# A change to a kernel

A Trainium2 kernel in Tile. Each change is traced through the code before it is run; then its result is given, and at the end why.

## The inputs

From the reference program:

~~~python
D_MODEL = 1024
BATCH = 1
SEQ = 1024
DEPTH = 1
D_PLE = 256
M_HEADS = 4
M_HEAD_DIM = 128
M_WIDTH = M_HEADS * M_HEAD_DIM
M_CONV = 5
M_CHUNK = 64
N_GATE = 4 * M_HEADS
A_HEADS = 8
A_KV_HEADS = 2
A_HEAD_DIM = 64
A_WIDTH = A_HEADS * A_HEAD_DIM
A_KV_WIDTH = A_KV_HEADS * A_HEAD_DIM
A_GROUP = A_HEADS // A_KV_HEADS
WINDOW = 128
A_BLOCK = 128
MIX_WIDTH = M_WIDTH + A_WIDTH
IN_WIDTH = 4 * M_WIDTH + N_GATE + A_WIDTH + 2 * A_KV_WIDTH
D_FF = ((-(-8 * D_MODEL // 3) + 255) // 256) * 256
ALPHA = (2 * DEPTH) ** 0.25
BETA = (8 * DEPTH) ** -0.25
LN_EPS = 1e-5
MH_EPS = 1e-6
kernel_name = "hybrid_mlstm_swa_deepnorm_encoder"
_first_inputs = setup_inputs
_narrow_inputs = setup_inputs
~~~

The reference program's inputs, by name, type and shape:

~~~text
x: float32 [1, 1024, 1024]
p: float32 [1, 1, 1024, 256]
w_in: float32 [1, 1024, 2832]
b_gate: float32 [1, 16]
conv_w: float32 [1, 5, 1024]
conv_b: float32 [1, 1024]
mlstm_norm_g: float32 [1, 512]
attn_sink: float32 [1, 8]
w_out: float32 [1, 1024, 1024]
ln1_g: float32 [1, 1024]
ln1_b: float32 [1, 1024]
w_ffn_in: float32 [1, 1024, 5632]
w_ffn_out: float32 [1, 2816, 1024]
ln2_g: float32 [1, 1024]
ln2_b: float32 [1, 1024]
w_ple_gate: float32 [1, 1024, 1024]
w_ple_proj: float32 [1, 256, 1024]
~~~

## The kernel

This version passes the check below. Parts that the changes do not touch are left out, as marked.

~~~python
from contextlib import ExitStack
import concourse.bass as bass
import concourse.tile as tile
from concourse import mybir
from concourse._compat import with_exitstack
F32 = mybir.dt.float32
F32R = mybir.dt.float32r
AF = mybir.ActivationFunctionType
ALU = mybir.AluOpType
AX = mybir.AxisListType
PSUM = bass.MemoryType.PSUM
DRAM = bass.MemoryType.DRAM
P = 128
D = 1024
S = 1024
KT = D // P
NT = S // P
MH = 4
AH = 8
FT = 22
ALPHA = 2.0 ** 0.25
LN_EPS = 1e-5
MH_EPS = 1e-6
BIG = 1e30
C0W = 272
RA = (1, 3, 1)
RM = 2.0
NPL = 2
@with_exitstack
def hybrid_layer(
    ctx: ExitStack,
    tc: tile.TileContext,
    xT, xn, pT, wc0, wqk, waq, wv, wo, wout, wffi, wffo, wpg, wpp,
    cols, bgate, sinkr, ln1g, ln1b, ln2g, ln2b, identd, nrd, maskd,
    out,
):
    nc = tc.nc
    pe, act, dve, pool = nc.tensor, nc.scalar, nc.vector, nc.gpsimd
    const = ctx.enter_context(tc.tile_pool(name="const", bufs=1))
    xp = ctx.enter_context(tc.tile_pool(name="xp", bufs=1))
    yp = ctx.enter_context(tc.tile_pool(name="yp", bufs=1))
    wp = ctx.enter_context(tc.tile_pool(name="wp", bufs=1))
    pj = ctx.enter_context(tc.tile_pool(name="pj", bufs=3, space=PSUM))
    dr = ctx.enter_context(tc.tile_pool(name="dr", bufs=1, space=DRAM))
    NX = 16
# ... lines 46 to 49 left out
    def section_sb(name):
        scope_s.close()
        cur["wk"] = scope_s.enter_context(tc.tile_pool(name="wk" + name, bufs=1, reuse_waits="tile"))
    def section_ps(name, psum):
        scope_p.close()
        cur["ps"] = scope_p.enter_context(tc.tile_pool(name="ps" + name, bufs=1, space=PSUM, reuse_waits="tile"))
        cur["psn"] = psum
    def section(name, psum):
        section_sb(name)
        section_ps(name, psum)
    def W(shape, dt, name, bufs=1, tag=None):
        return cur["wk"].tile(shape, dt, name=name, tag=tag or name, bufs=bufs)
    def X(shape, dt, name):
        return xp.tile(shape, dt, name=name, tag="X", bufs=NX)
    def Y(shape, dt, name):
        return yp.tile(shape, dt, name=name, tag="Y", bufs=8)
    def bank(name, tag):
        return cur["ps"].tile([P, 512], F32, name=name, tag=tag, bufs=cur["psn"][tag])
    def pjb(name):
        return pj.tile([P, 512], F32, name=name, tag="pj")
    def flat(t):
        return t.rearrange("p a b -> p (a b)")
    def split(dst_hi, dst_lo, src, eng_lo=None):
        act.copy(dst_hi, src)
        if eng_lo == "halves":
            for c in range(2):
                cs = slice(c * 512, c * 512 + 512)
                pool.tensor_tensor(dst_lo[:, cs], src[:, cs], dst_hi[:, cs].bitcast(F32), ALU.subtract)
            return
        (eng_lo or pool).tensor_tensor(dst_lo, src, dst_hi.bitcast(F32), ALU.subtract)
    def load_w(src, shape, name, eng_lo=None, raw=None):
        if raw is None:
            raw = wp.tile([P] + shape, F32, name="raw_" + name, tag="raw", bufs=2)
        nc.sync.dma_start(raw, src)
        hi = wp.tile([P] + shape, F32R, name="hi_" + name, tag="whi", bufs=4)
        lo = wp.tile([P] + shape, F32R, name="lo_" + name, tag="wlo", bufs=4)
        f = flat if len(shape) == 2 else (lambda t: t)
        split(f(hi), f(lo), f(raw), eng_lo)
        return hi, lo
    last = {}
    def mm3(o, ah, al, bh, bl, start, stop, goes_on=False):
        pe.matmul(o, ah, bh, start=start, stop=False, skip_group_check=goes_on)
        pe.matmul(o, ah, bl, start=False, stop=False, skip_group_check=goes_on)
        last["mm"] = pe.matmul(o, al, bh, start=False, stop=stop, skip_group_check=goes_on)
    fillers, running, done = [], [], set()
    def until(name):
        while name not in done:
            fill(1)
    def fill(n):
# ... lines 99 to 114 left out
    def fillr():
        owed[0] += RM
        fill(int(owed[0]))
        owed[0] -= int(owed[0])
    def drain(n=0):
        while len(fillers) + len(running) > n:
            fill(1)
    def filler(load, body):
        st = {}
        def once():
            if "w" not in st:
                st["w"] = load()
        return {"load": once, "body": lambda: body(st["w"])}
    def proj_T(src, name, evac):
        def body(w):
            wh, wl = w
            for hf in range(2):
                o = pjb("pj_" + name)
                for kt in range(KT):
                    kp, j = divmod(kt, 2)
                    mm3(o, wh[:, kt, :], wl[:, kt, :], xh[kp, hf][:, j, :], xl[kp, hf][:, j, :], kt == 0, kt == KT - 1)
                    yield 1
                evac(o, hf)
            done.add(name)
        return filler(lambda: load_w(src, [8, P], name), body)
    section("S", {"c": 5})
    one_c = const.tile([P, 1], F32, name="one_c")
# ... lines 142 to 144 left out
    c0_cuts = [(0, 2), (2, 5), (5, 8)]
    def load_x(kp, hf, eng_lo, halves=False):
        raw = W([P, 2, 512], F32, f"xraw{kp}{hf}", 11, "xraw")
        h = X([P, 2, 512], F32R, f"xh{kp}{hf}")
# ... lines 149 to 154 left out
        def half(j):
            nc.sync.dma_start(raw[:, j, :], xT[kp, hf][:, j, :])
            split(h[:, j, :], l[:, j, :], raw[:, j, :], eng_lo)
        return half
    def load_c0(i):
        a, b = c0_cuts[i]
        raw = W([P, b - a, C0W], F32, f"c0raw{i}", 11, "xraw")
# ... lines 162 to 164 left out
        hi = wp.tile([P, b - a, C0W], F32R, name="hi_c00", tag="whi", bufs=4)
        lo = wp.tile([P, b - a, C0W], F32R, name="lo_c00", tag="wlo", bufs=4)
        c0.append((hi, lo))
        def part(j):
            nc.sync.dma_start(raw[:, j, :], wc0[:, j, :])
            split(hi[:, j, :], lo[:, j, :], raw[:, j, :], dve)
        return part
    def c0_at(kt):
        for i, (a, b) in enumerate(c0_cuts):
            if a <= kt < b:
                return c0[i][0][:, kt - a, :], c0[i][1][:, kt - a, :]
    def xs(kt, t):
        hf, tt = divmod(t, 4)
        kp, j = divmod(kt, 2)
        s = slice(tt * P, (tt + 1) * P)
        return xh[kp, hf][:, j, s], xl[kp, hf][:, j, s]
    first = [load_c0(0)] + [load_x(0, hf, dve, True) for hf in range(2)]
    for j in range(2):
        for piece in first:
# ... lines 184 to 192 left out
    ident = const.tile([P, P], F32, name="ident")
    nc.sync.dma_start(ident, identd)
    bg = const.tile([P, 16], F32, name="bg")
    nc.sync.dma_start(bg, bgate.to_broadcast([P, 16]))
    colt = const.tile([P, 8, 8], F32, name="colt")
    nc.sync.dma_start(colt, cols)
    snk = const.tile([P, 4, 2], F32, name="snk")
    nc.sync.dma_start(snk.rearrange("p a b -> p (a b)"), sinkr.to_broadcast([P, 8]))
    mhalf = const.tile([P, 4], F32, name="mhalf")
    dve.memset(mhalf, -0.5)
    nsnk = const.tile([P, 4, 2], F32, name="nsnk")
# ... lines 204 to 206 left out
        def evac(o, hf):
            if hf == 0:
                q2[j] = [Y([P, S], F32R, f"q2_{j}_{i}") for i in range(2)]
                biasd[j] = W([P, 2, 384], F32, "bias", 1)
                for i in range(2):
                    dve.tensor_scalar(biasd[j][:, i, :], nr, float(2.0 ** -(j + 4 * i + 1)), None, ALU.mult)
            cs = slice(hf * 512, hf * 512 + 512)
            for i in range(2):
                src = o[i * 64:i * 64 + 64, :]
                act.activation(q2[j][i][0:64, cs], src, AF.Copy, scale=0.125)
                dve.scalar_tensor_tensor(q2[j][i][64:128, cs], src, 0.125, q2[j][i][0:64, cs].bitcast(F32), ALU.mult, ALU.subtract)
        return proj_T(waq[j], f"aq{j}", evac)
    qk = {}
    def qk_tile(ct):
        def evac(o, hf):
            if hf == 0:
                pre = qk["pre", ct] = prep.tile([P, S + 4], F32, name="pre", tag="pre")
# ... lines 224 to 238 left out
    for kt in range(KT):
# ... lines 240 to 246 left out
    prep = scope_c.enter_context(tc.tile_pool(name="prep", bufs=1, reuse_waits="tile"))
# ... lines 248 to 252 left out
    GI = W([P, 2, MH, NT], F32, "GI")
    GF = W([P, 2, MH, NT], F32, "GF")
# ... lines 255 to 265 left out
    for hf in range(2):
# ... lines 267 to 327 left out
    mc = gB[:G64, 280:284]
# ... lines 329 to 335 left out
    mwd = dr.tile([2, MH, NT, 2, P], F32, name="mwd")
# ... lines 337 to 347 left out
    gcol = const.tile([P, 4, 64], F32, name="gcol")
# ... lines 349 to 352 left out
    mixa = dr.tile([2, 2, 2, P, S], F32, name="mixa")
    vd = dr.tile([NT, P, 512], F32, name="vd")
    vu = []
    for kp in range(4):
        raw = wp.tile([P, 2, 512], F32, name=f"vraw{kp}", tag="raw", bufs=2)
# ... lines 358 to 360 left out
    def v_tile(t):
        def body(w):
            o = pjb("pn_v")
            for kt in range(KT):
                ah, al = xs(kt, t)
                kp, j = divmod(kt, 2)
                mm3(o, ah, al, vu[kp][0][:, j, :], vu[kp][1][:, j, :], kt == 0, kt == KT - 1)
                yield 1
            vo = W([P, 512], F32, "vo", 1)
            act.copy(vo, o)
            nc.sync.dma_start(vd[t], vo)
        return filler(lambda: None, body)
    ed, etd, opd = {}, {}, {}
    def span(n):
        k0, k1 = max(0, n - 1), min(NT, n + 2)
        return k0, k1, (k1 - k0) * P
    def scores(j, n):
        until(f"aq{j}")
        k0, k1, L = span(n)
# ... lines 380 to 400 left out
        k0, k1, L = span(n)
# ... lines 402 to 413 left out
        k0, k1, L = span(n)
# ... lines 415 to 447 left out
    def o_tile(h):
        def evac(o, hf):
            if hf == 0:
                sod[h] = Y([P, S], F32, f"so{h}")
            act.activation(sod[h][:, hf * 512:hf * 512 + 512], o, AF.Sigmoid)
        return proj_T(wo[h], f"o{h}", evac)
    hsd = {}
    def mlstm_head(h):
# ... lines 456 to 463 left out
        for hf in range(2):
# ... lines 465 to 497 left out
        for hf in range(2):
# ... lines 499 to 520 left out
            for cc in range(4):
# ... lines 522 to 524 left out
                for d in range(2):
                    no_c = c == (0, 7)[d]
                    o = nd[:, d * 129:d * 129 + 129]
                    pe.matmul(o, pw[d][:, cc, :], va, start=True, stop=no_c)
                    if not no_c:
                        pe.matmul(o, qw[d][:, cc, :], Cs[d][:, c, :], start=False, stop=True)
                ndv = nd[:, 0:258].rearrange("p (d e) -> p d e", e=129)
                den = W([P, 2, 2], F32, "den", 4)
                dve.tensor_copy(den[:, 0, :], ndv[:, :, 128])
                dve.scalar_tensor_tensor(den[:, 1, :], den[:, 0, :], -1.0, den[:, 0, :], ALU.mult, ALU.max)
                dve.tensor_tensor(den[:, 1, :], den[:, 1, :], cFL.rearrange("p (d x) -> p d x", d=2)[:, :, h * 8 + c], ALU.max)
                dve.reciprocal(den[:, 1, :], den[:, 1, :])
                act.activation(hs[:, cc, :], ndv[:, 0, 0:128], AF.Copy, scale=den[:, 1, 0:1])
                dve.scalar_tensor_tensor(hs[:, cc, :], ndv[:, 1, 0:128], den[:, 1, 1:2], hs[:, cc, :], ALU.mult, ALU.add)
                dve.bn_stats(bs[:, cc, :], hs[:, cc, :])
                dve.bn_aggr(mv[:, cc, :], bs[:, cc, :])
                fillr()
            rs = W([P, 4], F32, "rs", 2)
            dve.tensor_scalar(rs, mv[:, :, 1], MH_EPS, None, ALU.add)
            pool.tensor_tensor(rs, rs, mhalf, ALU.pow)
            for cc in range(4):
                dve.tensor_scalar(hs[:, cc, :], hs[:, cc, :], mv[:, cc, 0:1], rs[:, cc:cc + 1], ALU.subtract, ALU.mult)
            hsd[h, hf] = hs
    def gated(h):
        until(f"o{h}")
        so = sod[h]
        for hf in range(2):
            hs = hsd[h, hf]
            tr = bank("tr", "ma")
            for cc in range(4):
                pe.transpose(tr[:, cc * P:(cc + 1) * P], hs[:, cc, :], ident)
            ss = so[:, hf * 512:hf * 512 + 512]
            dve.scalar_tensor_tensor(ss, tr, colt[:, h, 6:7], ss, ALU.mult, ALU.mult)
            fillr()
    def finish(h, hf):
        hp, hj = divmod(h, 2)
        if hj == 0:
            mh[hp, hf] = X([P, 2, 512], F32R, f"mh{hp}{hf}")
            ml[hp, hf] = X([P, 2, 512], F32R, f"ml{hp}{hf}")
        split(mh[hp, hf][:, hj, :], ml[hp, hf][:, hj, :], sod[h][:, hf * 512:hf * 512 + 512], dve)
    ya = [None] * NT
    stat, x1h, x1l = {}, {}, {}
    def out_proj(t, nh, kps, u, first):
        hf, tt = divmod(t, 4)
        s = slice(tt * P, (tt + 1) * P)
        o = pjb("yo")
        for kp in kps:
            for j in range(2):
                mm3(o, mh[kp, hf][:, j, s], ml[kp, hf][:, j, s], u[nh, kp][0][:, j, :], u[nh, kp][1][:, j, :],
                    kp == kps[0] and j == 0, kp == kps[1] and j == 1)
                yield 1
        ys = ya[t][:, nh * 512:nh * 512 + 512]
        if first:
            dve.scalar_tensor_tensor(ys, ys, ALPHA, o, ALU.mult, ALU.add)
        else:
            dve.tensor_tensor(ys, ys, o, ALU.add)
            if nh == 0:
                stat[t] = W([P, 2, 6], F32, "st1", 8)
            dve.bn_stats(stat[t][:, nh, :], ys)
    def load_wout(kps, eng):
        return {(nh, kp): load_w(wout[nh, kp], [2, 512], f"wo{nh}{kp}", eng) for nh in range(2) for kp in kps}
    def out_att(u):
        for jp in range(2):
            for hf in range(2):
                mh[2 + jp, hf] = X([P, 2, 512], F32R, f"mh{2 + jp}{hf}")
                ml[2 + jp, hf] = X([P, 2, 512], F32R, f"ml{2 + jp}{hf}")
                for q, dst in enumerate((mh, ml)):
                    nc.sync.dma_start(dst[2 + jp, hf].bitcast(F32), mixa[q, jp, :, :, hf * 512:hf * 512 + 512].rearrange("j p s -> p j s"))
        for nh in range(2):
            for t in range(NT):
                if nh == 0:
                    ya[t] = Y([P, D], F32, f"y{t}")
                    nc.sync.dma_start(ya[t], xn[t])
                yield from out_proj(t, nh, (2, 3), u, True)
    fillers += [qk_tile(2), qk_tile(3), qk_tile(4), qk_tile(5), o_tile(0), qk_tile(6), qk_tile(7), o_tile(1), o_tile(2), o_tile(3),
                filler(lambda: load_wout((2, 3), pool), out_att)]
    for h in range(MH):
        mlstm_head(h)
# ... lines 603 to 605 left out
        for hf in range(2):
            finish(h, hf)
    gated(MH - 1)
    for hf in range(2):
        finish(MH - 1, hf)
    drain()
    scope_s.close()
    scope_c.close()
    section("F", {"xt": 2, "fo": 3})
    def F4(shape, dt, name):
        return W(shape, dt, name, 16, "F4")
    g1a = F4([P, D], F32, "g1a")
    nc.sync.dma_start(g1a, ln1g.to_broadcast([P, D]))
    b1a = F4([P, D], F32, "b1a")
    nc.sync.dma_start(b1a, ln1b.to_broadcast([P, D]))
    def ln1_norm(t):
        y = ya[t]
        mv = W([P, 2], F32, "mv1", 3)
        rs = W([P, 2], F32, "rs1", 3)
        dve.bn_aggr(mv, stat[t])
        dve.tensor_scalar(rs[:, 0:1], mv[:, 1:2], LN_EPS, None, ALU.add)
        pool.tensor_tensor(rs[:, 0:1], rs[:, 0:1], mhalf[:, 0:1], ALU.pow)
        dve.scalar_tensor_tensor(rs[:, 1:2], mv[:, 0:1], -1.0, rs[:, 0:1], ALU.mult, ALU.mult)
        for nh in range(2):
            ys = y[:, nh * 512:nh * 512 + 512]
            act.activation(ys, ys, AF.Identity, scale=rs[:, 0:1], bias=rs[:, 1:2])
            dve.tensor_tensor(ys, ys, g1a[:, nh * 512:nh * 512 + 512], ALU.mult)
            pool.tensor_tensor(ys, ys, b1a[:, nh * 512:nh * 512 + 512], ALU.add)
        nc.sync.dma_start(yd[t], y)
    def ln1_tr(t):
        hf, tt = divmod(t, 4)
        s = slice(tt * P, (tt + 1) * P)
        y = ya[t]
        if tt == 0:
            for kp in range(4):
                x1h[kp, hf] = (F4 if hf == 0 else X)([P, 2, 512], F32R, f"x1h{kp}{hf}")
                x1l[kp, hf] = (F4 if hf == 0 else X)([P, 2, 512], F32R, f"x1l{kp}{hf}")
        for q in range(2):
            tb = bank("x1t", "xt")
            for kk in range(4):
                kt = q * 4 + kk
                pe.transpose(tb[:, kk * P:(kk + 1) * P], y[:, kt * P:(kt + 1) * P], ident)
            for kk2 in range(2):
                kp = q * 2 + kk2
                tv = tb[:, kk2 * 256:kk2 * 256 + 256].rearrange("p (a b) -> p a b", b=P)
                act.copy(x1h[kp, hf][:, :, s], tv)
                dve.tensor_tensor(x1l[kp, hf][:, :, s], tv, x1h[kp, hf][:, :, s].bitcast(F32), ALU.subtract)
    yd = dr.tile([NT, P, D], F32, name="yd")
    u = load_wout((0, 1), dve)
    for t in range(4):
        list(out_proj(t, 0, (0, 1), u, False))
    for t in range(NT):
        list(out_proj(t, 1, (0, 1), u, False))
        if t < 4:
            list(out_proj(t + 4, 0, (0, 1), u, False))
        ln1_norm(t)
        if t >= 1:
            ln1_tr(t - 1)
    NPR = FT // 2
    HB = {1: 0, 2: 1, 7: 2, 6: 3, 5: 4, 4: 5, 3: 6}
    SB = {7: 0, 3: 1, 5: 2, 6: 3}
    hb = [dr.tile([7, P, 2, 512], F32, name=f"hb{q}") for q in range((NPR + 1) // 2)]
    sb = [dr.tile([4, P, 2, 512], F32, name=f"sb{q}") for q in range((NPR + 1) // 2)]
    hy = {}
    def hidden(i):
        r, k = divmod(i, 2)
        if k == 0:
            hy[r] = Y([P, 2, 512], F32, f"ya{r}"), Y([P, 2, 512], F32, f"yb{r}")
        return hy[r][0][:, k, :], hy[r][1][:, 1 - k, :]
    def to_dram(dst, m0, r, src):
        n = src.shape[1]
        nc.sync.dma_start(dst[r // 2][m0:m0 + n, :, r % 2, :].rearrange("m p c -> p m c"), src)
    def hidden_sums(r):
        ta, tb = hy[r]
        b00, b10, b11, b01 = ta[:, 0, :], ta[:, 1, :], tb[:, 0, :], tb[:, 1, :]
        tc_, td = Y([P, 2, 512], F32, f"yc{r}"), Y([P, 2, 512], F32, f"yd{r}")
        for dst, x, y_ in ((tc_[:, 0, :], b01, b11), (tc_[:, 1, :], b00, tc_[:, 0, :]),
                           (td[:, 0, :], b01, b00), (td[:, 1, :], b10, tc_[:, 1, :])):
            dve.tensor_tensor(dst, x, y_, ALU.subtract)
        to_dram(hb, 0, r, ta)
        to_dram(hb, 2, r, tc_)
        to_dram(hb, 4, r, td)
        to_dram(hb, 6, r, tb[:, 0:1, :])
    def weight_sums(r):
        a0, a1 = X([P, 2, 512], F32, f"sa{r}"), X([P, 2, 512], F32, f"sb{r}")
        nc.sync.dma_start(a0, wffo[r, 0])
        nc.sync.dma_start(a1, wffo[r, 1])
        x00, x01, x10, x11 = a0[:, 0, :], a0[:, 1, :], a1[:, 0, :], a1[:, 1, :]
        dve.tensor_tensor(x00, x10, x00, ALU.subtract)
        dve.tensor_tensor(x10, x10, x11, ALU.add)
        dve.tensor_tensor(x11, x00, x11, ALU.add)
        dve.tensor_tensor(x01, x01, x11, ALU.subtract)
        to_dram(sb, 0, r, a0)
        to_dram(sb, 2, r, a1)
    def blk(k, hf):
        return [(x1h[2 * k + q, hf], x1l[2 * k + q, hf]) for q in range(2)]
    def f32(t):
        return t.bitcast(F32)
    def ffn_plain(i, w, hf):
        b = []
        for q in range(2):
            o = pjb("fi")
            for kt in range(KT):
                kp, j = divmod(kt, 2)
                mm3(o, w[q][0][:, kt, :], w[q][1][:, kt, :], x1h[kp, hf][:, j, :], x1l[kp, hf][:, j, :], kt == 0, kt == KT - 1)
            b.append(o)
        g = hd[i][hf]
        act.activation(g, b[0], AF.Silu)
        dve.tensor_tensor(g, g, b[1], ALU.mult)
    def plain_w(i):
        return [load_w(wffi[i, q], [8, P], f"fi{i}{q}", "halves") for q in range(2)]
    def staging(shape, name, tag="raw", bufs=2):
        return wp.tile(shape, F32, name=name, tag=tag, bufs=bufs)
    def diff(new, plus, minus, name, engs, stage):
        r = []
        for q in range(2):
            h, l = new([P, 2, 512], F32R, f"{name}h{q}"), new([P, 2, 512], F32R, f"{name}l{q}")
            t = flat(stage([P, 2, 512], f"{name}s{q}"))
            eng = engs[q]
            eng.tensor_tensor(t, flat(f32(plus[q][0])), flat(f32(minus[q][0])), ALU.subtract)
            eng.tensor_tensor(t, t, flat(f32(plus[q][1])), ALU.add)
            eng.tensor_tensor(t, t, flat(f32(minus[q][1])), ALU.subtract)
            act.copy(flat(h), t)
            dve.tensor_tensor(flat(l), t, flat(f32(h)), ALU.subtract)
            r.append((h, l))
        return r
    def wino_w(i):
        rg = wp.tile([P, 8, P], F32, name=f"rg{i}", tag="raw", bufs=2)
        nc.sync.dma_start(rg, wffi[i, 0])
        ru = wp.tile([P, 8, P], F32, name=f"ru{i}", tag="raw", bufs=2)
        nc.sync.dma_start(ru, wffi[i, 1])
        def pair(k):
            return (wp.tile([P, 8, P], F32R, name=f"a{k}h{i}", tag="whi", bufs=4),
                    wp.tile([P, 8, P], F32R, name=f"a{k}l{i}", tag="wlo", bufs=4))
        lo, up = slice(0, 4), slice(4, 8)
        def tmp(name):
            return W([P, 4, P], F32, f"{name}{i}", 2, "tmp")
        def halves(pr, sl, src):
            split(pr[0][:, sl, :], pr[1][:, sl, :], src, dve)
        p1 = pair(1)
        split(flat(p1[0]), flat(p1[1]), flat(rg), dve)
        s3, s2 = tmp("s3"), tmp("s2")
        (dve if i == NPL else pool).tensor_tensor(s3, ru[:, lo, :], rg[:, lo, :], ALU.subtract)
        (dve if i == NPL else pool).tensor_tensor(s2, s3, ru[:, up, :], ALU.add)
        p4, p2, p3 = pair(4), pair(2), pair(3)
        halves(p4, lo, s3)
        s4 = tmp("s4")
        pool.tensor_tensor(s4, rg[:, up, :], s2, ALU.subtract)
        halves(p2, lo, s2)
        halves(p2, up, s4)
        s1 = tmp("s1")
        pool.tensor_tensor(s1, ru[:, lo, :], ru[:, up, :], ALU.add)
        halves(p3, up, s1)
        halves(p3, lo, ru[:, up, :])
        return (p1, 0), (p1, 4), (p2, 4), (p3, 0), (p3, 4), (p2, 0), (p4, 0)
    us = {}
    def ffn_wino(i, w):
        r, k = divmod(i, 2)
        ha, hb_ = hidden(i)
        if k == 0:
            us[r] = X([P, 2, 512], F32, f"us{r}")
        u = us[r][:, k, :]
        def prod(m, o, first):
            (pr, k0), bb = w[m - 1], bs[m - 1]
            for kt in range(4):
                q, j = divmod(kt, 2)
                mm3(o, pr[0][:, k0 + kt, :], pr[1][:, k0 + kt, :], bb[q][0][:, j, :], bb[q][1][:, j, :],
                    first and kt == 0, kt == 3, not first)
        oa, ob, oc = bank("ma", "w"), pjb("mb"), bank("mc", "w")
        od = pjb("md") if i == NPL else None
        prod(1, oa, True)
        act.copy(ha, oa)
        prod(2, ob, True)
        add(ha, ha, ob)
        act.activation(ha, ha, AF.Silu)
        if od is not None:
            prod(3, od, True)
            prod(5, oc, True)
            act.copy(u, oc)
        prod(6, oa, False)
        act.copy(hb_, oa)
        if od is None:
            prod(5, oc, True)
            act.copy(u, oc)
        prod(7, oa, False)
        add(u, u, oa)
        if od is None:
            prod(3, oc, False)
            add(hb_, hb_, oc)
        else:
            add(hb_, hb_, od)
            add(hb_, hb_, oc)
        act.activation(hb_, hb_, AF.Silu)
        dve.tensor_tensor(hb_, hb_, u, ALU.mult)
        prod(4, oa, False)
        dve.tensor_tensor(ha, ha, oa, ALU.mult)
    def add(dst, x, y_, eng=None):
        (eng or dve).tensor_tensor(dst, x, y_, ALU.add)
    w = [plain_w(i) for i in range(NPL)]
    ln1_tr(7)
    hd = [hidden(i) for i in range(NPL)]
    ffn_plain(0, w[0], 0)
    t1 = diff(X, blk(0, 1), blk(0, 0), "t1", (dve, dve), staging)
    t3 = diff(F4, blk(0, 1), blk(1, 1), "t3", (pool, pool), lambda sh, n: F4(sh, F32, n))
    t2 = diff(X, blk(1, 1), t1, "t2", (dve, dve), lambda sh, n: F4(sh, F32, n))
    t4 = diff(F4, blk(1, 0), t2, "t4", (dve, pool), lambda sh, n: X(sh, F32, n))
    ffn_plain(0, w[0], 1)
    for i in range(1, NPL):
        for hf in (1, 0):
            ffn_plain(i, w[i], hf)
    section_ps("G", {"w": 5})
    b11, b21, b22 = blk(0, 0), blk(1, 0), blk(1, 1)
    bs = [b11, b21, b22, t4, t1, t2, t3]
    hidden_sums(0)
    summed = 0
    for i in range(NPL, FT):
        ffn_wino(i, wino_w(i))
        if i % 2:
            hidden_sums(i // 2)
        while summed < min(NPR, (i - NPL + 1) * 2 // 3):
            weight_sums(summed)
            summed += 1
    ya = []
    for t in range(NT):
        ya.append(Y([P, D], F32, f"x1{t}"))
        nc.sync.dma_start(ya[t], yd[t])
    MORDER = (1, 2, 7, 6, 5, 3, 4)
    AOF = {1: (0, 0), 2: (0, 1), 7: (1, 0), 6: (1, 0), 5: (0, 0), 3: (0, 1), 4: (1, 1)}
    BOF = {1: (0, 0), 2: (1, 0), 7: (0, 1), 6: (0, 1), 5: (0, 0), 3: (1, 1), 4: (1, 0)}
    ASUM = {7: ((1, 0), (1, 0), (0, 0), ALU.subtract), 6: ((1, 0), (1, 0), (1, 1), ALU.add),
            5: ((0, 0), (0, 0), (1, 0), ALU.add), 3: ((0, 1), (0, 1), (1, 0), ALU.subtract)}
    BSUM = {7: ((0, 1), (0, 1), (1, 1), ALU.subtract), 6: ((0, 1), (0, 0), (0, 1), ALU.subtract),
            5: ((0, 0), (1, 1), (0, 1), ALU.subtract), 4: ((1, 0), (1, 0), (0, 1), ALU.subtract)}
    def block_sum(raws, what, u, eng):
        if what is not None:
            (dst, x, y_, op), (r, nj) = what, u
            eng.tensor_tensor(raws[dst][r][:, :nj, :], raws[x][r][:, :nj, :], raws[y_][r][:, :nj, :], op)
    def piece(new, raw, nj, name, eng):
        h, l = new(name)
        act.copy(h[:, :nj, :], raw[:, :nj, :])
        eng.tensor_tensor(l[:, :nj, :], raw[:, :nj, :], f32(h[:, :nj, :]), ALU.subtract)
        return h, l
    def wpair(name):
        return [wp.tile([P, 2, 512], F32R, name=f"{name}{c}", tag=f"w{c}", bufs=4) for c in ("hi", "lo")]
    def fpair(name):
        return [F4([P, 2, 512], F32R, f"{name}{c}") for c in ("hi", "lo")]
    def run(o, units, tts=range(4)):
        for ui, (a, b, nj) in enumerate(units):
            for j in range(nj):
                for tt in tts:
                    s = slice(tt * P, (tt + 1) * P)
                    mm3(o[tt], b[0][:, j, s], b[1][:, j, s], a[0][:, j, :], a[1][:, j, :],
                        ui == 0 and j == 0, ui == len(units) - 1 and j == nj - 1)
    def temps(new, name):
        ts = [new([P, 2, 512], F32, f"{name}{i}") for i in range(2)]
        return [ts[tt // 2][:, tt % 2, :] for tt in range(4)]
    def yv(nh, hf, tt):
        return ya[hf * 4 + tt][:, nh * 512:nh * 512 + 512]
    def load_h(new, src, name, eng):
        a, b = new(name)
        for j in range(2):
            raw = W([P, 512], F32, f"r_{name}{j}", 2, "tmp")
            nc.sync.dma_start(raw, src[:, j, :])
            split(a[:, j, :], b[:, j, :], raw, eng)
        return a, b
    def load_raw(new, src, name):
        t = new([P, 2, 512], F32, name)
        nc.sync.dma_start(t, src)
        return t
    def embed(g, nh, hf, tt):
        act.activation(g, g, AF.Sigmoid)
        o = pjb("plp")
        s = slice(tt * P, (tt + 1) * P)
        for j in range(2):
            mm3(o, pu[hf][0][:, j, s], pu[hf][1][:, j, s], wu[nh][0][:, j, :], wu[nh][1][:, j, :], j == 0, j == 1)
        dve.tensor_tensor(g, g, o, ALU.mult)
        ys = yv(nh, hf, tt)
        dve.scalar_tensor_tensor(ys, ys, ALPHA, g, ALU.mult, ALU.add)
    def tmpg(name):
        return W([P, 512], F32, name, 2, "tmp")
    rawg = {}
    for (nh, k), new in (((0, 0), X), ((0, 1), X), ((1, 0), staging), ((1, 1), F4)):
        rawg[nh, k] = [load_raw((lambda sh, dt, n: staging(sh, n)) if new is staging else new, wpg[nh, 2 * k + q], f"wpg{nh}{k}{q}")
                       for q in range(2)]
    pu, wu = {}, {}
    gs = {}
    for m in MORDER:
        for q in range(2):
            block_sum(rawg, ASUM.get(m), (q, 2), (dve, pool)[q])
        units = [(piece(wpair, rawg[AOF[m]][q], 2, f"g{m}{q}", (dve, pool)[q]), bs[m - 1][q], 2) for q in range(2)]
        o = [bank(f"pg{m}{tt}", "w") for tt in range(4)]
        run(o, units)
        if m == 1:
            gs["c"] = temps(F4, "pc")
        if m == 2:
            wu[0] = load_h(fpair, wpp[0], "wpp0", dve)
            pu[0] = load_h(fpair, pT[0], "p0", dve)
        if m == 7:
            gs["v"] = temps(F4, "pv")
            pu[1] = load_h(fpair, pT[1], "p1", pool)
            wu[1] = load_h(lambda n: [X([P, 2, 512], F32R, f"{n}{c}") for c in ("hi", "lo")], wpp[1], "wpp1", pool)
        cs, vs = gs["c"], gs.get("v")
        for tt in range(4):
            if m == 1:
                act.copy(cs[tt], o[tt])
            elif m == 2:
                e = tmpg("e2")
# ... lines 913 to 924 left out
            elif m == 3:
                add(cs[tt], cs[tt], o[tt])
                embed(cs[tt], 0, 1, tt)
            else:
                add(vs[tt], vs[tt], o[tt])
                embed(vs[tt], 1, 0, tt)
    g2b = staging([P, D], "g2b")
    nc.sync.dma_start(g2b, ln2g.to_broadcast([P, D]))
    b2b = staging([P, D], "b2b")
    nc.sync.dma_start(b2b, ln2b.to_broadcast([P, D]))
    AW = {1: (0, 0), 2: (0, 1), 4: (1, 1)}
    cnt = [0]
    def new_pair(name):
        cnt[0] += 1
        return (wpair if cnt[0] % 3 == 0 else fpair)(name)
    def unit(m, q):
        nj = min(2, NPR - 2 * q)
        xa = X([P, 2, 512], F32, f"fa{m}{q}")
        if m in AW:
            nh, k = AW[m]
            nc.sync.dma_start(xa[:, :nj, :], wffo[2 * q:2 * q + nj, nh, :, k, :].rearrange("r p c -> p r c"))
        else:
            nc.sync.dma_start(xa[:, :nj, :], sb[q][SB[m]][:, :nj, :])
        xb = X([P, 2, 512], F32, f"fb{m}{q}")
        nc.sync.dma_start(xb[:, :nj, :], hb[q][HB[m]][:, :nj, :])
        return piece(new_pair, xa, nj, f"wo{m}{q}", dve), piece(new_pair, xb, nj, f"ho{m}{q}", dve), nj
    def run_out(o, units, first, tts=range(4)):
        for ui, (a, b, nj) in enumerate(units):
            for j in range(nj):
                for tt in tts:
                    s = slice(tt * P, (tt + 1) * P)
                    mm3(o[tt], b[0][:, j, s], b[1][:, j, s], a[0][:, j, :], a[1][:, j, :],
                        first and ui == 0 and j == 0, ui == len(units) - 1 and j == nj - 1, not first)
    def ffn_out():
        for t in range(NT):
            stat[t] = W([P, 2, 6], F32, "st2", 8)
        oa = [bank(f"oa{tt}", "w") for tt in range(4)]
        ob = None
        dst = {1: (0, 0), 2: (0, 0), 6: (0, 1), 5: (1, 1), 7: (1, 1), 3: (0, 1), 4: (1, 0)}
        for m in (1, 2, 6, 5, 7, 3, 4):
            if m in (2, 5):
                ob = [pjb(f"ob{m}{tt}") if tt < 3 else bank(f"ob{m}{tt}", "w") for tt in range(4)]
            o = ob if m in (2, 5, 3) else oa
            units = [unit(m, q) for q in range((NPR + 1) // 2)]
            first = m in (1, 2, 5)
            if m != 4:
                run_out(o, units, first)
            nh, hf = dst[m]
            for tt in range(4):
                if m == 4:
                    run_out(o, units, first, [tt])
                y, t = yv(nh, hf, tt), hf * 4 + tt
                add(y, y, o[tt])
# ... lines 978 to 989 left out
        for nh in range(2):
# ... lines 991 to 1000 left out
    def a(n):
        return np.asarray(inp[n], dtype=np.float32)
# ... lines 1003 to 1014 left out
    def nat(w):
        return w.reshape(4, 2, P, -1, 512).transpose(3, 0, 2, 1, 4)
# ... lines 1017 to 1041 left out
_ORDER = ["xT", "xn", "pT", "wc0", "wqk", "waq", "wv", "wo", "wout", "wffi", "wffo", "wpg", "wpp",
          "cols", "bgate", "sinkr", "ln1g", "ln1b", "ln2g", "ln2b", "identd", "nrd", "maskd"]
def kernel(**inputs):
# ... lines 1045 to 1049 left out
    for name in _ORDER:
        arr = lay[name]
        arrays[f"in_{name}_dram"] = arr
        args.append(nc.dram_tensor(f"in_{name}_dram", arr.shape, F32, kind="ExternalInput").ap())
    args.append(nc.dram_tensor("out_0_dram", (S, D), F32, kind="ExternalOutput").ap())
# ... lines 1055 to 1059 left out
~~~

## The check

Each version is built for the chip and then run in the instruction-level simulator with its race detector on. The run must end, and the outputs must be finite and agree with the reference within bounds. A version can fail by a data race, a semaphore race, a deadlock, NaN or inf, wrong values, a read of memory that it has not written, or a refusal by the build. The simulator fills memory that was never written with NaN and refuses most reads of bytes that still belong to an earlier tile. Tile gives a tile its slot at its first write; tiles of one tag take their slots in the order in which the code first writes them, while other ready work may be reordered; a deadlock over slots is found when the kernel is built.

## Change 1, to the kernel above

~~~diff
--- before.py
+++ after.py
@@ -25,7 +25,6 @@
 C0W = 272
 RA = (1, 3, 1)
 RM = 2.0
-NPL = 2
 @with_exitstack
 def hybrid_layer(
     ctx: ExitStack,
@@ -611,7 +610,7 @@
     drain()
     scope_s.close()
     scope_c.close()
-    section("F", {"xt": 2, "fo": 3})
+    section("F", {"w": 5})
     def F4(shape, dt, name):
         return W(shape, dt, name, 16, "F4")
     g1a = F4([P, D], F32, "g1a")
@@ -632,24 +631,61 @@
             dve.tensor_tensor(ys, ys, g1a[:, nh * 512:nh * 512 + 512], ALU.mult)
             pool.tensor_tensor(ys, ys, b1a[:, nh * 512:nh * 512 + 512], ALU.add)
         nc.sync.dma_start(yd[t], y)
+    def new_block(news, name):
+        return [(new([P, 2, 512], F32R, f"{name}h{q}"), new([P, 2, 512], F32R, f"{name}l{q}")) for q, new in enumerate(news)]
+    def tr_block(src, blk, tt):
+        s = slice(tt * P, (tt + 1) * P)
+        tb = bank("x1t", "w")
+        for kk in range(4):
+            pe.transpose(tb[:, kk * P:(kk + 1) * P], src[:, kk * P:(kk + 1) * P], ident)
+        for q in range(2):
+            tv = tb[:, q * 256:q * 256 + 256].rearrange("p (a b) -> p a b", b=P)
+            act.copy(blk[q][0][:, :, s], tv)
+            dve.tensor_tensor(blk[q][1][:, :, s], tv, blk[q][0][:, :, s].bitcast(F32), ALU.subtract)
+    bx = {}
+    lohi = slice(0, 512), slice(512, 1024)
     def ln1_tr(t):
         hf, tt = divmod(t, 4)
-        s = slice(tt * P, (tt + 1) * P)
-        y = ya[t]
+        if t == 0:
+            bx["b11"], bx["b21"] = new_block((F4, F4), "b11"), new_block((F4, F4), "b21")
+        if t == 4:
+            bx["b22"] = new_block((F4, F4), "b22")
+        if hf == 0:
+            tr_block(ya[t][:, lohi[0]], bx["b11"], tt)
+            tr_block(ya[t][:, lohi[1]], bx["b21"], tt)
+        else:
+            tr_block(ya[t][:, lohi[1]], bx["b22"], tt)
+    def t_sums(tt):
+        y1, y2 = ya[tt], ya[tt + 4]
+        eng = dve if tt == 3 else pool
         if tt == 0:
-            for kp in range(4):
-                x1h[kp, hf] = (F4 if hf == 0 else X)([P, 2, 512], F32R, f"x1h{kp}{hf}")
-                x1l[kp, hf] = (F4 if hf == 0 else X)([P, 2, 512], F32R, f"x1l{kp}{hf}")
-        for q in range(2):
-            tb = bank("x1t", "xt")
-            for kk in range(4):
-                kt = q * 4 + kk
-                pe.transpose(tb[:, kk * P:(kk + 1) * P], y[:, kt * P:(kt + 1) * P], ident)
-            for kk2 in range(2):
-                kp = q * 2 + kk2
-                tv = tb[:, kk2 * 256:kk2 * 256 + 256].rearrange("p (a b) -> p a b", b=P)
-                act.copy(x1h[kp, hf][:, :, s], tv)
-                dve.tensor_tensor(x1l[kp, hf][:, :, s], tv, x1h[kp, hf][:, :, s].bitcast(F32), ALU.subtract)
+            bx["t1"], bx["t3"] = new_block((X, X), "t1"), new_block((X, X), "t3")
+        eng.tensor_tensor(y2[:, lohi[1]], y2[:, lohi[0]], y2[:, lohi[1]], ALU.subtract)
+        eng.tensor_tensor(y2[:, lohi[0]], y2[:, lohi[0]], y1[:, lohi[0]], ALU.subtract)
+        pool.tensor_tensor(y1[:, lohi[0]], y1[:, lohi[0]], y2[:, lohi[1]], ALU.subtract)
+        pool.tensor_tensor(y1[:, lohi[1]], y1[:, lohi[1]], y1[:, lohi[0]], ALU.subtract)
+        tr_block(y2[:, lohi[0]], bx["t1"], tt)
+        tr_block(y2[:, lohi[1]], bx["t3"], tt)
+    def t_sums_late():
+        bx["t2"], bx["t4"] = new_block((X, X), "t2"), new_block((F4, X), "t4")
+        for tt in range(4):
+            tr_block(ya[tt][:, lohi[0]], bx["t2"], tt)
+        for tt in range(4):
+            tr_block(ya[tt][:, lohi[1]], bx["t4"], tt)
+    def wino_w1(i, new):
+        rg, ru = new(f"rg{i}"), new(f"ru{i}")
+        nc.sync.dma_start(rg, wffi[i, 0])
+        nc.sync.dma_start(ru, wffi[i, 1])
+        p1 = w_pair(i, 1)
+        split(flat(p1[0]), flat(p1[1]), flat(rg), dve)
+        return rg, ru, p1
+    def w_pair(i, k):
+        return (wp.tile([P, 8, P], F32R, name=f"a{k}h{i}", tag="whi", bufs=4),
+                wp.tile([P, 8, P], F32R, name=f"a{k}l{i}", tag="wlo", bufs=4))
+    def raw8(name):
+        return wp.tile([P, 8, P], F32, name=name, tag="raw", bufs=2)
+    def raw8f(name):
+        return F4([P, 8, P], F32, name)
     yd = dr.tile([NT, P, D], F32, name="yd")
     u = load_wout((0, 1), dve)
     for t in range(4):
@@ -661,6 +697,12 @@
         ln1_norm(t)
         if t >= 1:
             ln1_tr(t - 1)
+        if t >= 6:
+            t_sums(t - 6)
+        if t == 3:
+            ws = [wino_w1(0, raw8), wino_w1(1, raw8f)]
+    ln1_tr(7)
+    t_sums(2)
     NPR = FT // 2
     HB = {1: 0, 2: 1, 7: 2, 6: 3, 5: 4, 4: 5, 3: 6}
     SB = {7: 0, 3: 1, 5: 2, 6: 3}
@@ -687,7 +729,7 @@
         to_dram(hb, 4, r, td)
         to_dram(hb, 6, r, tb[:, 0:1, :])
     def weight_sums(r):
-        a0, a1 = X([P, 2, 512], F32, f"sa{r}"), X([P, 2, 512], F32, f"sb{r}")
+        a0, a1 = F4([P, 2, 512], F32, f"sa{r}"), F4([P, 2, 512], F32, f"sb{r}")
         nc.sync.dma_start(a0, wffo[r, 0])
         nc.sync.dma_start(a1, wffo[r, 1])
         x00, x01, x10, x11 = a0[:, 0, :], a0[:, 1, :], a1[:, 0, :], a1[:, 1, :]
@@ -697,57 +739,20 @@
         dve.tensor_tensor(x01, x01, x11, ALU.subtract)
         to_dram(sb, 0, r, a0)
         to_dram(sb, 2, r, a1)
-    def blk(k, hf):
-        return [(x1h[2 * k + q, hf], x1l[2 * k + q, hf]) for q in range(2)]
     def f32(t):
         return t.bitcast(F32)
-    def ffn_plain(i, w, hf):
-        b = []
-        for q in range(2):
-            o = pjb("fi")
-            for kt in range(KT):
-                kp, j = divmod(kt, 2)
-                mm3(o, w[q][0][:, kt, :], w[q][1][:, kt, :], x1h[kp, hf][:, j, :], x1l[kp, hf][:, j, :], kt == 0, kt == KT - 1)
-            b.append(o)
-        g = hd[i][hf]
-        act.activation(g, b[0], AF.Silu)
-        dve.tensor_tensor(g, g, b[1], ALU.mult)
-    def plain_w(i):
-        return [load_w(wffi[i, q], [8, P], f"fi{i}{q}", "halves") for q in range(2)]
     def staging(shape, name, tag="raw", bufs=2):
         return wp.tile(shape, F32, name=name, tag=tag, bufs=bufs)
-    def diff(new, plus, minus, name, engs, stage):
-        r = []
-        for q in range(2):
-            h, l = new([P, 2, 512], F32R, f"{name}h{q}"), new([P, 2, 512], F32R, f"{name}l{q}")
-            t = flat(stage([P, 2, 512], f"{name}s{q}"))
-            eng = engs[q]
-            eng.tensor_tensor(t, flat(f32(plus[q][0])), flat(f32(minus[q][0])), ALU.subtract)
-            eng.tensor_tensor(t, t, flat(f32(plus[q][1])), ALU.add)
-            eng.tensor_tensor(t, t, flat(f32(minus[q][1])), ALU.subtract)
-            act.copy(flat(h), t)
-            dve.tensor_tensor(flat(l), t, flat(f32(h)), ALU.subtract)
-            r.append((h, l))
-        return r
-    def wino_w(i):
-        rg = wp.tile([P, 8, P], F32, name=f"rg{i}", tag="raw", bufs=2)
-        nc.sync.dma_start(rg, wffi[i, 0])
-        ru = wp.tile([P, 8, P], F32, name=f"ru{i}", tag="raw", bufs=2)
-        nc.sync.dma_start(ru, wffi[i, 1])
-        def pair(k):
-            return (wp.tile([P, 8, P], F32R, name=f"a{k}h{i}", tag="whi", bufs=4),
-                    wp.tile([P, 8, P], F32R, name=f"a{k}l{i}", tag="wlo", bufs=4))
+    def wino_w2(i, rg, ru, p1):
         lo, up = slice(0, 4), slice(4, 8)
         def tmp(name):
             return W([P, 4, P], F32, f"{name}{i}", 2, "tmp")
         def halves(pr, sl, src):
             split(pr[0][:, sl, :], pr[1][:, sl, :], src, dve)
-        p1 = pair(1)
-        split(flat(p1[0]), flat(p1[1]), flat(rg), dve)
         s3, s2 = tmp("s3"), tmp("s2")
-        (dve if i == NPL else pool).tensor_tensor(s3, ru[:, lo, :], rg[:, lo, :], ALU.subtract)
-        (dve if i == NPL else pool).tensor_tensor(s2, s3, ru[:, up, :], ALU.add)
-        p4, p2, p3 = pair(4), pair(2), pair(3)
+        pool.tensor_tensor(s3, ru[:, lo, :], rg[:, lo, :], ALU.subtract)
+        pool.tensor_tensor(s2, s3, ru[:, up, :], ALU.add)
+        p4, p2, p3 = w_pair(i, 4), w_pair(i, 2), w_pair(i, 3)
         halves(p4, lo, s3)
         s4 = tmp("s4")
         pool.tensor_tensor(s4, rg[:, up, :], s2, ALU.subtract)
@@ -757,72 +762,71 @@
         pool.tensor_tensor(s1, ru[:, lo, :], ru[:, up, :], ALU.add)
         halves(p3, up, s1)
         halves(p3, lo, ru[:, up, :])
-        return (p1, 0), (p1, 4), (p2, 4), (p3, 0), (p3, 4), (p2, 0), (p4, 0)
+        return {3: (p2, 4), 4: (p3, 0), 5: (p3, 4), 6: (p2, 0), 7: (p4, 0)}
     us = {}
-    def ffn_wino(i, w):
+    def prod(w, m, o, first):
+        (pr, k0), bb = w[m], bs[m]
+        for kt in range(4):
+            q, j = divmod(kt, 2)
+            mm3(o, pr[0][:, k0 + kt, :], pr[1][:, k0 + kt, :], bb[q][0][:, j, :], bb[q][1][:, j, :],
+                first and kt == 0, kt == 3, not first)
+    def wino_a(i, p1):
         r, k = divmod(i, 2)
         ha, hb_ = hidden(i)
         if k == 0:
             us[r] = X([P, 2, 512], F32, f"us{r}")
-        u = us[r][:, k, :]
-        def prod(m, o, first):
-            (pr, k0), bb = w[m - 1], bs[m - 1]
-            for kt in range(4):
-                q, j = divmod(kt, 2)
-                mm3(o, pr[0][:, k0 + kt, :], pr[1][:, k0 + kt, :], bb[q][0][:, j, :], bb[q][1][:, j, :],
-                    first and kt == 0, kt == 3, not first)
-        oa, ob, oc = bank("ma", "w"), pjb("mb"), bank("mc", "w")
-        od = pjb("md") if i == NPL else None
-        prod(1, oa, True)
+        w = {1: (p1, 0), 2: (p1, 4)}
+        oa, ob = bank("ma", "w"), pjb("mb")
+        prod(w, 1, oa, True)
         act.copy(ha, oa)
-        prod(2, ob, True)
+        prod(w, 2, ob, True)
         add(ha, ha, ob)
         act.activation(ha, ha, AF.Silu)
-        if od is not None:
-            prod(3, od, True)
-            prod(5, oc, True)
+        return ha, hb_, us[r][:, k, :], oa
+    def wino_b(i, w, ha, hb_, u, oa):
+        oc = bank("mc", "w")
+        if i == 0:
+            od = pjb("md")
+            prod(w, 3, od, True)
+            act.copy(hb_, od)
+            prod(w, 5, oc, True)
             act.copy(u, oc)
-        prod(6, oa, False)
-        act.copy(hb_, oa)
-        if od is None:
-            prod(5, oc, True)
+            add(hb_, hb_, oc)
+            t_sums_late()
+            bs[6], bs[4] = bx["t2"], bx["t4"]
+            prod(w, 6, oa, False)
+            add(hb_, hb_, oa)
+            prod(w, 7, oa, False)
+            add(u, u, oa)
+        else:
+            prod(w, 6, oa, False)
+            act.copy(hb_, oa)
+            prod(w, 5, oc, True)
             act.copy(u, oc)
-        prod(7, oa, False)
-        add(u, u, oa)
-        if od is None:
-            prod(3, oc, False)
-            add(hb_, hb_, oc)
-        else:
-            add(hb_, hb_, od)
+            prod(w, 7, oa, False)
+            add(u, u, oa)
+            prod(w, 3, oc, False)
             add(hb_, hb_, oc)
         act.activation(hb_, hb_, AF.Silu)
         dve.tensor_tensor(hb_, hb_, u, ALU.mult)
-        prod(4, oa, False)
+        prod(w, 4, oa, False)
         dve.tensor_tensor(ha, ha, oa, ALU.mult)
     def add(dst, x, y_, eng=None):
         (eng or dve).tensor_tensor(dst, x, y_, ALU.add)
-    w = [plain_w(i) for i in range(NPL)]
-    ln1_tr(7)
-    hd = [hidden(i) for i in range(NPL)]
-    ffn_plain(0, w[0], 0)
-    t1 = diff(X, blk(0, 1), blk(0, 0), "t1", (dve, dve), staging)
-    t3 = diff(F4, blk(0, 1), blk(1, 1), "t3", (pool, pool), lambda sh, n: F4(sh, F32, n))
-    t2 = diff(X, blk(1, 1), t1, "t2", (dve, dve), lambda sh, n: F4(sh, F32, n))
-    t4 = diff(F4, blk(1, 0), t2, "t4", (dve, pool), lambda sh, n: X(sh, F32, n))
-    ffn_plain(0, w[0], 1)
-    for i in range(1, NPL):
-        for hf in (1, 0):
-            ffn_plain(i, w[i], hf)
-    section_ps("G", {"w": 5})
-    b11, b21, b22 = blk(0, 0), blk(1, 0), blk(1, 1)
-    bs = [b11, b21, b22, t4, t1, t2, t3]
-    hidden_sums(0)
+    bs = {1: bx["b11"], 2: bx["b21"], 3: bx["b22"], 5: bx["t1"], 7: bx["t3"]}
+    w2 = {0: wino_w2(0, *ws[0])}
+    early = [wino_a(0, ws[0][2])]
+    t_sums(3)
+    early.append(wino_a(1, ws[1][2]))
     summed = 0
-    for i in range(NPL, FT):
-        ffn_wino(i, wino_w(i))
+    for i in range(FT):
+        if i > 1:
+            ws.append(wino_w1(i, raw8))
+            early.append(wino_a(i, ws[i][2]))
+        wino_b(i, w2[0] if i == 0 else wino_w2(i, *ws[i]), *early[i])
         if i % 2:
             hidden_sums(i // 2)
-        while summed < min(NPR, (i - NPL + 1) * 2 // 3):
+        while summed < min(NPR, (i - 1) * 2 // 3):
             weight_sums(summed)
             summed += 1
     ya = []
@@ -892,7 +896,7 @@
     for m in MORDER:
         for q in range(2):
             block_sum(rawg, ASUM.get(m), (q, 2), (dve, pool)[q])
-        units = [(piece(wpair, rawg[AOF[m]][q], 2, f"g{m}{q}", (dve, pool)[q]), bs[m - 1][q], 2) for q in range(2)]
+        units = [(piece(wpair, rawg[AOF[m]][q], 2, f"g{m}{q}", (dve, pool)[q]), bs[m][q], 2) for q in range(2)]
         o = [bank(f"pg{m}{tt}", "w") for tt in range(4)]
         run(o, units)
         if m == 1:
~~~

### Trace

1. Hunks in order:
   - `NPL` goes.
   - `section("F", ...)` now asks for five `w` banks instead of `xt` 2 and `fo` 3.
   - `ln1_tr` is rewritten around `new_block`, `tr_block`, `t_sums`, `t_sums_late`: tags F4 and X, bank `w`.
   - `wino_w1`/`w_pair`/`raw8`/`raw8f` use tags whi, wlo, raw, F4.
   - The layer-norm loop calls `t_sums` from t = 6 and prefetches `ws` at t = 3.
   - `weight_sums` moves from X to F4.
   - `ffn_plain` and `diff` go; `wino_w2`, `prod`, `wino_a`, `wino_b` replace `wino_w` and `ffn_wino`.
   - `section_ps("G", ...)` goes and `bs` becomes a dict.
   - `run` for the gate product indexes `bs[m]`.

2. PSUM space. `pj` has 3 bufs and `w` has 5, so 8 banks of 2 KiB, which is the whole of PSUM by the Trainium skill's PSUM page. `bank("x1t", "w")` finds its key in `cur["psn"]`. The space fits.

3. Are the algebraic blocks the same? Write lo1, hi1, lo2, hi2 for the halves of token rows 0-3 and 4-7. `t_sums` sets hi2 to lo2 - hi2 (old t3), then lo2 to lo2 - lo1 (old t1), lo1 to lo1 - t3, and hi1 to hi1 minus that. Old t2 was hi2 - t1 = hi2 - lo2 + lo1, equal to lo1 - t3; old t4 was hi1 - t2. Values agree. The store `nc.sync.dma_start(yd[t], y)` precedes each in-place change and Tile orders that write after the read.

   Row order: `t_sums(0)` at t = 6 touches ya[0] and ya[4]; `ln1_tr(4)` ran at t = 5. `t_sums(1)` at t = 7 follows `ln1_tr(5)`. `t_sums(2)` follows `ln1_tr(6)`, and `t_sums(3)` follows `ln1_tr(7)`. Each original transpose is written before its overwrite.

4. Engines: the added pool operations read and write SBUF only. The `tv` subtraction from PSUM is on dve with one PSUM input. Legal.

5. The whi tag, 4 slots. `load_wout((0, 1), dve)` fills 4. At t = 3 `out_proj(7, 0, ...)` has been written, so u[0,0] and u[0,1] can go, and the p1 tiles of i = 0 and 1 take their slots. `wino_w2(0)` wants three more while u[1,*] frees two. Is p3 stuck? It waits for p1 of i = 0, whose last readers are prod 1 and 2 in `wino_a(0)`; those need only b11, b21, p1 and banks, not p3. The slot comes free, so this closes. For i = 1, p4 can take the slot of p1(1), read out by `wino_a(1)`. The raw tag holds rg0 and ru0, while rg1 and ru1 are F4.

6. Banks in the first trips: oa of i = 0 and oa of i = 1 stay held, oc makes three, and two remain for the x1t transposes, each released by its copies. `pj`: mb, mb, md. No shortage.

7. Y, 8 slots: `hidden(0)` first writes ha while ya[4] to ya[6] have their last reads already written; `hidden_sums(0)` comes after `t_sums_late`, which finishes ya[0] to ya[3]. This closes too.

8. F4, 16 slots. g1a, b1a, b11 (4), b21 (4), b22 (4), rg1, ru1 make 16. The F4 half of t4 takes 2 freed by g1a and b1a after `ln1_norm(7)`. `weight_sums` starts when (i - 1) * 2 // 3 reaches 1, at i = 3, after rg1 and ru1 have been read; it gets 2 slots. It ends at i = 18 with 11 done. After the loop 14 stay live.

9. X, 16 slots (`NX = 16`). At t = 6 the 8 tiles mh/ml of kp 0 and 1 are live; t1 (4) and t3 (4) bring 16. t2 is `(X, X)`, 4 tiles, and t4 is `(F4, X)`, 2 in X, both after the out projection. So 14 are held and `us[r]` rotates through the other 2. The loop runs at i = 0, a middle i, and i = 21 alike.

10. What happens to X after the loop? The blocks are still wanted by the gate product, where `bs[m][q]` is read for every m of `MORDER = (1, 2, 7, 6, 5, 3, 4)`. X-resident blocks are t3 (m = 7), t2 (m = 6), t1 (m = 5) and half of t4 (m = 4). m = 1 and m = 2 read b11 and b21, which are F4 and release no X slot.

    The table `((0, 0), X), ((0, 1), X), ((1, 0), staging), ((1, 1), F4)` loads two X tiles for each of the first two keys. With us[10] released, rawg[0,0] takes slots 15 and 16. rawg[0,1] makes 17 and 18.

    Compare the old count: b22 in X (`blk(1, 1)`, hf 1) 4, t1 4, t2 4, so 12, plus 4 raws, exactly 16. The old F4 held b11, b21, t3 and t4. The diff exchanged b22 and t3 and put half of t4 into X, which adds 2.

11. Can rawg[0,0] be released early? It is read at m = 1, again as the `y_` of `ASUM[7]`, and rewritten and read at m = 5. So it lives until m = 5. The earliest X release is t3, after the m = 7 matmuls.

12. Can m = 7 run before m = 2? m = 2 takes `AOF[2] = (0, 1)`, so its pieces g20 and g21 need rawg[0,1] loaded. The pieces of m = 7 are `wpair` tiles of tags whi and wlo, written in code after g20 and g21; tiles of one tag are first written in code order. So g70 waits for g20, g20 for rawg[0,1][0], that for a slot of t3, and t3 for matmuls that read g70. The `w` banks add the same order: pg2 comes before pg7. The circle has no exit, whatever ready work is reordered.

13. The F4 demand there is milder: 14 live plus rawg[1,1] is 16, and b11 leaves after m = 1 for the temps of `gs["c"]`. No other cycle is needed.

14. Hidden lines (the end of `ffn_out`, lines 913 to 924, lines 46 to 49) do not enter the count; `X` takes `bufs=NX` in view. No refusal, unwritten read or unordered access came up earlier in the steps. The forecast is that the build will find a slot cycle in tag X at the loading of rawg[0,1]: 14 block tiles plus 4 raws over 16 slots, certain on every schedule.

Verdict before the run: it deadlocks (chance of passing: 4 in 100).

### Result

The version deadlocked.

~~~text
DeadlockException: Deadlock detected!
Tile g2b_8787 (needed by I-8788, InstDMACopy from kernel.py::936) is waiting for a slot of tag 'raw' of pool 'wp' (bufs=2); all of that tag's slots are held by wpg100_8103, wpg101_8105.
Tile wpg010_8099 (needed by I-8100, InstDMACopy from kernel.py::877) is waiting for a slot of tag 'X' of pool 'xp' (bufs=16); all of that tag's slots are held by t1h0_4768, t1h1_4770, t1l0_4769, t1l1_4771, t2h0_5036, t2h1_5038, t2l0_5037, t2l1_5039, t3h0_4772, t3h1_4774, t3l0_4773, t3l1_4775, t4h1_5042, t4l1_5043, wpg000_8095, wpg001_8097.
Tile p0hi_8247 (needed by I-8251, InstTensorCopy from kernel.py::72) is waiting for a slot of tag 'F4' of pool 'wkF' (bufs=16); all of that tag's slots are held by b21h0_4482, b21h1_4484, b21l0_4483, b21l1_4485, b22h0_4718, b22h1_4720, b22l0_4719, b22l1_4721, pc0_8171, pc1_8172, t4h0_5040, t4l0_5041, wpg110_8107, wpg111_8109, wpp0hi_8237, wpp0lo_8238.
If the tiles on a line above must be live at the same time, raise bufs= for their tag or give some of them another tag.
  line 1059, in kernel: with tile.TileContext(nc, schedule_with_timeline_sim=True) as tc:
~~~

## Trying a fix

Steps 10 to 12 found this fault: `wpg010_8099` waits on tag 'X' behind fourteen tiles of t1 to t4 and `wpg000`, `wpg001`. The repair needs two fewer X tiles before m = 7; 'F4' has two spare slots, if `rawg[1, 1]` and `pu[1]` move to X.

~~~diff
--- before.py
+++ after.py
@@ -889,5 +889,5 @@
         return W([P, 512], F32, name, 2, "tmp")
     rawg = {}
-    for (nh, k), new in (((0, 0), X), ((0, 1), X), ((1, 0), staging), ((1, 1), F4)):
+    for (nh, k), new in (((0, 0), X), ((0, 1), F4), ((1, 0), staging), ((1, 1), X)):
         rawg[nh, k] = [load_raw((lambda sh, dt, n: staging(sh, n)) if new is staging else new, wpg[nh, 2 * k + q], f"wpg{nh}{k}{q}")
                        for q in range(2)]
@@ -907,5 +907,5 @@
         if m == 7:
             gs["v"] = temps(F4, "pv")
-            pu[1] = load_h(fpair, pT[1], "p1", pool)
+            pu[1] = load_h(lambda n: [X([P, 2, 512], F32R, f"{n}{c}") for c in ("hi", "lo")], pT[1], "p1", pool)
             wu[1] = load_h(lambda n: [X([P, 2, 512], F32R, f"{n}{c}") for c in ("hi", "lo")], wpp[1], "wpp1", pool)
         cs, vs = gs["c"], gs.get("v")
~~~

X starts at 14 + 2 and F4 at 14 + 2. After m = 7, t3 frees four X slots for `rawg[1, 1]`, first used at m = 6, and `pu[1]`; t2 then serves `wu[1]`. F4 drops b11 and b21, eight slots, and gains pc, wpp0, p0 and pv, eight tiles. The risks are a use in left-out lines 913 to 924 and a fault later in the output product; neither count suggests one. Chance of passing: 86 in 100.

The patched version passed the check.

The run confirms the new placement as one patch, on the simulator and not on a chip. It tested neither hunk alone. The patch cures the fault: the same bytes find slots, and only three placements change, between the tags X and F4. It gives up an overlap: in change 1 `rawg[1, 1]` took the two F4 slots beside the fourteen block tiles, with no wait for a block to leave, and now it waits for t3 to leave after m = 7, just before its use at m = 6.

## Why change 1 failed

The rule is the one stated in the check: tiles of one tag are first written in code order. A tile that waits for a slot therefore cannot be helped by a release that itself needs a later tile of a tag the waiting tile's users write first.

Before the change, `b22`, `t1` and `t2` were the only blocks in X, 12 tiles, and both early raw pairs fitted beside them.

On a chip. The build stops while the instructions are being ordered, so no program exists and nothing reaches a chip.

The trace in hindsight. Steps 10 to 12 decided it, and they hold.

Step 9 is false: "the 8 tiles mh/ml of kp 0 and 1 are live" at t = 6. The hf 0 tiles are last read by `out_proj(3, 1, ...)`, so 4 still have reads ahead, and `t1` with `t3` brings 12, not "16". The finding does not use it.

Step 13's F4 count agrees with the message once `b11` has given its four slots to `pc0`, `pc1`, `wpp0hi` and `wpp0lo`. The F4 wait needs no cycle of its own: `p0hi` waits for `b21` to leave after m = 2, and m = 2 waits for `rawg[0, 1]`. In the patched version F4 again starts at 14 + 2, and `p0` gets its slots. The patch also moved `pu[1]` out of F4, so its run does not show that change 1 had no further cycle there.

To carry over. When a change moves long-lived tiles between slot tags, recount each tag at the next phase's loads, and check whether the first release depends on a tile still waiting for a slot of that tag.
